# A change to a kernel

A Trainium2 kernel in Tile. Each change is traced through the code before it is run; then its result is given, and at the end why.

## The inputs

From the reference program:

~~~python
D_MODEL = 1024
BATCH = 1
SEQ = 1024
DEPTH = 1
DEC_BATCH = 8
DEC_SEQ = 1
PAST_LEN = 2048
PAGE_SIZE = 128
MIX_WIDTH = 2 * D_MODEL
SSD_WIDTH = MIX_WIDTH // 2
SSD_HEAD_DIM = 64
SSD_HEADS = SSD_WIDTH // SSD_HEAD_DIM
SSD_GROUPS = 4
SSD_HEADS_PER_GROUP = SSD_HEADS // SSD_GROUPS
SSD_STATE = 128
SSD_CHUNK = 128
CONV_W = 4
CONV_DIM = SSD_WIDTH + 2 * SSD_GROUPS * SSD_STATE
ATT_WIDTH = MIX_WIDTH // 4
ATT_HEAD_DIM = 64
ATT_HEADS = ATT_WIDTH // ATT_HEAD_DIM
DILATED_PAIRS = ((128, 1), (512, 4), (2048, 16))
MAX_WINDOW = 2048
ATT_BLOCK = 128
ROPE_THETA = 500000.0
ROPE_DIM = ATT_HEAD_DIM // 4
MEM_LEN = 256
CROSS_WIDTH = MIX_WIDTH // 4
CROSS_HEADS = 4
CROSS_HEAD_DIM = CROSS_WIDTH // CROSS_HEADS
NORM_EPS = 1e-6
N_IN = 2 * SSD_WIDTH + 2 * SSD_GROUPS * SSD_STATE + SSD_HEADS + 4 * ATT_WIDTH + 2 * CROSS_WIDTH
kernel_name = 'hymba_ssd_dilated_swa_memxattn_step'
F32 = jnp.float32
~~~

The reference program's inputs, by name, type and shape:

~~~text
x_prompt: float32 [1, 1024, 1024]
x_sample: float32 [8, 1, 1024]
mem_prompt: float32 [1, 256, 1024]
cache_win_k: float32 [1, 8, 2048, 8, 64]
cache_win_v: float32 [1, 8, 2048, 8, 64]
cache_mem_k: float32 [1, 8, 256, 4, 128]
cache_mem_v: float32 [1, 8, 256, 4, 128]
state_conv: float32 [1, 8, 3, 2048]
state_ssm: float32 [1, 8, 16, 64, 128]
pos_sample: int32 [8, 1]
ln_g: float32 [1, 1024]
w_in: float32 [1, 1024, 6160]
conv_w: float32 [1, 4, 2048]
conv_b: float32 [1, 2048]
dt_bias: float32 [1, 16]
a_log: float32 [1, 16]
d_skip: float32 [1, 16]
ssd_norm_g: float32 [1, 1024]
mem_norm_g: float32 [1, 1024]
w_mem_kv: float32 [1, 1024, 1024]
w_out: float32 [1, 2048, 1024]
final_norm_g: float32 [1024]
~~~

## The kernel

This version passes the check below. Parts that the changes do not touch are left out, as marked.

~~~python
import math
from collections import deque
from contextlib import ExitStack
import numpy as np
import concourse.bass as bass
import concourse.tile as tile
from concourse import mybir
from concourse._compat import with_exitstack
F32 = mybir.dt.float32
F32R = mybir.dt.float32r
I32 = mybir.dt.int32
AF = mybir.ActivationFunctionType
ALU = mybir.AluOpType
AX = mybir.AxisListType
PSUM = bass.MemoryType.PSUM
DRAM = bass.MemoryType.DRAM
P = 128
D = 1024
S = 1024
NB = 8
NT = S // P
KT = D // P
TOK = S + NB
CH = TOK // 3
EPS = 1e-6
BIG = 1.0e30
HUGE = 3.0e38
C_Z, C_X, C_B, C_C, C_DT = 0, 1024, 2048, 2560, 3072
C_Q, C_K, C_V, C_GA, C_QC, C_GC = 3088, 3600, 4112, 4624, 5136, 5648
@with_exitstack
def hybrid_step(ctx: ExitStack, tc: tile.TileContext, i, o, dbg=None):
    nc = tc.nc
    PE, ACT, DVE, POOL, SP = nc.tensor, nc.scalar, nc.vector, nc.gpsimd, nc.sync
    const = ctx.enter_context(tc.tile_pool(name="const", bufs=1))
    dram = ctx.enter_context(tc.tile_pool(name="dram", bufs=1, space=DRAM))
    phase = {}
    def psum_phase(name, **bufs):
        if phase:
            phase["guard"].__exit__(None, None, None)
        phase["guard"] = tc.tile_pool(name="psum" + name, bufs=1, space=PSUM, reuse_waits="tile")
        phase["pool"], phase["bufs"] = phase["guard"].__enter__(), bufs
    def bank(tag, name):
        return phase["pool"].tile([P, 512], F32, tag=tag, name=name, bufs=phase["bufs"][tag])
    psum_phase("A", acc=4, tp=2, o=2)
    def load(name, shape, dt=F32, src=None, pool=const):
        t = pool.tile(shape, dt, tag=name, name=name)
        SP.dma_start(t, i[name] if src is None else src)
        return t
    def as32(ap):
        return ap.bitcast(F32)
    def split(h, l, src, hi=ACT, lo=POOL, mid=None):
        if hi is ACT:
            ACT.copy(h, src)
        else:
            hi.tensor_copy(h, src)
        lo.tensor_tensor(l, src, as32(h), op=ALU.subtract)
    ident = load("ident", [P, P])
    identr = const.tile([P, P], F32R, tag="identr", name="identr")
    ACT.copy(identr, ident)
    nhalf = const.tile([P, 1], F32, tag="nhalf", name="nhalf")
    POOL.memset(nhalf, -0.5)
    def rstd(out, ss, n, scale, eps):
        POOL.tensor_scalar(out, ss, scale, eps, op0=ALU.mult, op1=ALU.add)
        POOL.tensor_tensor(out, out, nhalf[:n], op=ALU.pow)
    guards = {}
    def open_pool(name, side="left"):
        guards[name] = tc.tile_pool(name=name, bufs=1, side=side, reuse_waits="tile")
        return guards[name].__enter__()
    def close_pool(*names):
        for name in names:
            guards.pop(name).__exit__(None, None, None)
# ... lines 72 to 74 left out
    def add(name, prepare, work):
        fill.append([name, prepare, work, None])
    def spend(ns):
        now[0] += ns
        for b in list(background):
            if now[0] >= b[0]:
                wait = next(b[1], None)
                if wait is None:
                    background.remove(b)
                else:
                    b[0] = now[0] + wait
# ... lines 86 to 99 left out
    def until(name):
        while name not in finished:
            if not step():
                assert name in finished, name
    def drain():
        while step():
            pass
    def drive(main, ratio):
        owed = 0.0
        for ns in main:
            owed += -ns if ns < 0 else ns * ratio
            if ns > 0:
                spend(ns)
            while owed > 0:
                ns = step()
                if not ns:
                    owed = 0.0
                owed -= ns
    def later(ns, work):
        background.append([now[0] + ns, work])
    def settle():
        while background:
            b = min(background)
            now[0] = max(now[0], b[0])
            spend(0)
    small = ctx.enter_context(tc.tile_pool(name="small", bufs=1))
    sm_ = lambda shape, tag: small.tile(shape, F32, tag=tag, name=tag)
# ... lines 127 to 129 left out
    cat_d = dram.tile([2, NT, P, 8, P], F32, tag="cat_d", name="cat_d")
    z_d = dram.tile([8, P, S], F32, tag="z_d", name="z_d")
    hp_ = open_pool("hpool", "right")
    hTh = hp_.tile([P, KT, TOK], F32R, tag="hTh", name="hTh")
    hTl = hp_.tile([P, KT, TOK], F32R, tag="hTl", name="hTl")
# ... lines 135 to 139 left out
    def wpiece(name, src, n, dst=None):
        raw = wp_.tile([P, 2, 512], F32, tag="raw", name="raw_" + name, bufs=3)
        for ap, off in src:
            SP.dma_start(raw[:, :, off:off + ap.shape[1]], ap.rearrange("(k p) n -> p k n", p=P))
        h = wp_.tile([P, 2, 512], F32R, tag="wh", name="wh_" + name, bufs=6)
        l = wp_.tile([P, 2, 512], F32R, tag="wl", name="wl_" + name, bufs=6)
        split(h[:, :, :n], l[:, :, :n], raw[:, :, :n], lo=DVE)
        return h, l
    def wslot(name, cols, w=None):
        w = i["w_in"] if w is None else w
        out = []
        for j in range(4):
            off, src = 0, []
            for c0, n in cols:
                src.append((w[256 * j:256 * j + 256, c0:c0 + n], off))
                off += n
            out.append(wpiece(f"{name}{j}", src, off))
        return out
    def tok_major(ps, slot, xh, xl, n=512):
        for kt in range(KT):
            wh, wl = (t[:, kt % 2, :n] for t in slot[kt // 2])
            a, b = xh(kt), xl(kt)
            PE.matmul(ps, lhsT=a, rhs=wh, start=(kt == 0), stop=False)
            PE.matmul(ps, lhsT=a, rhs=wl, start=False, stop=False)
            PE.matmul(ps, lhsT=b, rhs=wh, start=False, stop=(kt == KT - 1))
    def fslot(name, c0, n=P, w=None):
        raw = w2_.tile([P, KT, P], F32, tag="fraw", name="raw_" + name, bufs=2)[:, :, :n]
        SP.dma_start(raw, (i["w_in"] if w is None else w)[:, c0:c0 + n].rearrange("(k p) n -> p k n", p=P))
        h = w2_.tile([P, KT, P], F32R, tag="fwh", name="wh_" + name, bufs=2)[:, :, :n]
        l = w2_.tile([P, KT, P], F32R, tag="fwl", name="wl_" + name, bufs=2)[:, :, :n]
        split(h, l, raw)
        return h, l
    q_d = dram.tile([S, 512], F32, tag="q_d", name="q_d")
    def gain(name, pool):
        t = pool.tile([P, D], F32, tag="gain", name=name)
        SP.dma_start(t, i[name].unsqueeze(0).to_broadcast([P, D]))
        return t
    def norm_T(pool, name, src, n, g, dh, dl):
        x = pool.tile([P, D], F32, tag="x", name="x_" + name, bufs=2)[:n]
        SP.dma_start(x, src)
        xs = pool.tile([P, D], F32, tag="xs", name="xs_" + name, bufs=2)[:n]
        ss = pool.tile([P, 1], F32, tag="ss", name="ss_" + name, bufs=2)[:n]
        ACT.activation(xs, x, AF.Square, accum_out=ss)
        rs = pool.tile([P, 1], F32, tag="rs", name="rs_" + name, bufs=2)[:n]
# ... lines 184 to 193 left out
    def rope(out, x, n, c, s, eng):
        t = xp_.tile([P, 4, 8, 8], F32, tag="ropet", name="ropet", bufs=2)[:n]
        cb, sb = (v.unsqueeze(1).to_broadcast([n, 8, 8]) for v in (c, s))
        x1, x2 = x[:, :, 0:8], x[:, :, 8:16]
        eng.tensor_tensor(t[:, 0], x1, cb, op=ALU.mult)
        eng.tensor_tensor(t[:, 1], x2, sb, op=ALU.mult)
        eng.tensor_tensor(t[:, 2], x2, cb, op=ALU.mult)
        eng.tensor_tensor(t[:, 3], x1, sb, op=ALU.mult)
        eng.tensor_tensor(out[:, :, 0:8], t[:, 0], t[:, 1], op=ALU.subtract)
        eng.tensor_tensor(out[:, :, 8:16], t[:, 2], t[:, 3], op=ALU.add)
    pos = load("pos_sample", [NB, 1], I32, pool=xc_)
    inv = load("inv", [NB, 8], src=i["inv"].unsqueeze(0).to_broadcast([NB, 8]), pool=xc_)
    posf = xc_.tile([NB, 1], F32, tag="posf", name="posf")
    DVE.tensor_copy(posf, pos)
    ang = xc_.tile([NB, 8], F32, tag="ang", name="ang")
    DVE.tensor_scalar(ang, inv, posf, None, op0=ALU.mult)
    turn = xc_.tile([NB, 8], F32, tag="turn", name="turn")
    turni = xc_.tile([NB, 8], I32, tag="turni", name="turni")
# ... lines 212 to 214 left out
    red = xc_.tile([NB, 8], F32, tag="red", name="red")
# ... lines 216 to 220 left out
    for sign in (1.0, -1.0):
        over = xc_.tile([NB, 8], F32, tag=f"over{sign}", name="over")
# ... lines 223 to 225 left out
    sin_s = xc_.tile([NB, 8], F32, tag="sin_s", name="sin_s")
    cos_s = xc_.tile([NB, 8], F32, tag="cos_s", name="cos_s")
    halfpi = xc_.tile([NB, 1], F32, tag="halfpi", name="halfpi")
    POOL.memset(halfpi, math.pi / 2)
    ACT.activation(sin_s, red, AF.Sin)
    neg = xc_.tile([NB, 8], F32, tag="neg", name="neg")
# ... lines 232 to 234 left out
    def norm_chunk(T):
        cs = slice(T * P, T * P + P) if T < NT else slice(S, TOK)
        src = i["x_prompt"][cs] if T < NT else i["x_sample"]
        norm_T(xp_, f"{T}", src, cs.stop - cs.start, ln_g, hTh[:, :, cs], hTl[:, :, cs])
    norm_chunk(0)
    qs_d = dram.tile([NB, 512], F32, tag="qs_d", name="qs_d")
    for name, c0, out, row in (("q", C_Q, q_d, qs_d), ("k", C_K, o["win_k"], o["win_k_s"]), ("v", C_V, o["win_v"], o["win_v_s"])):
        slot = wslot(name, [(c0, 512)])
        for T in range(NT + 1):
            if name == "q" and T < NT:
                norm_chunk(T + 1)
            n = P if T < NT else NB
            cs = slice(T * P, T * P + n)
            ps = bank("acc", f"{name}{T}")[:n]
            tok_major(ps, slot, lambda kt: hTh[:, kt, cs], lambda kt: hTl[:, kt, cs])
            t = xp_.tile([P, 512], F32, tag="qkv", name=f"{name}sb{T}", bufs=2)[:n]
            DVE.tensor_copy(t, ps)
            if name != "v":
                c, s = (cos[:, T], sin[:, T]) if T < NT else (cos_s, sin_s)
                v = t.rearrange("p (h d) -> p h d", h=8)
                rope(v, v, n, c, s, POOL)
            SP.dma_start(out[cs] if T < NT else row, t)
    def memory_kv():
        mth = xp_.tile([P, KT, 256], F32R, tag="mth", name="mth")
        mtl = xp_.tile([P, KT, 256], F32R, tag="mtl", name="mtl")
        mem_g = gain("mem_norm_g", xp_)
        for m in range(2):
            ms = slice(m * P, (m + 1) * P)
            norm_T(xp_, f"m{m}", i["mem_prompt"][ms], P, mem_g, mth[:, :, ms], mtl[:, :, ms])
        for f in range(8):
            wh, wl = fslot(f"m{f}", P * f, w=i["w_mem_kv"])
            ps = bank("acc", f"mem{f}")[:, :256]
            for kt in range(KT):
                PE.matmul(ps, lhsT=wh[:, kt], rhs=mth[:, kt], start=(kt == 0), stop=False)
                PE.matmul(ps, lhsT=wl[:, kt], rhs=mth[:, kt], start=False, stop=False)
                PE.matmul(ps, lhsT=wh[:, kt], rhs=mtl[:, kt], start=False, stop=(kt == KT - 1))
            t = xp_.tile([P, 256], F32, tag="mkv", name=f"mkv{f}", bufs=2)
            DVE.tensor_copy(t, ps)
            SP.dma_start(o["mem_k" if f < 4 else "mem_v"][:, f % 4], t)
    memory_kv()
    close_pool("xpool", "xcpool", "wpool")
    def feature_tile(name, c0, done, m=P):
        def work(wh, wl):
            for c in range(3):
                ps = bank("acc", f"{name}_{c}")[:m, :CH]
                cs = slice(c * CH, (c + 1) * CH)
                for kt in range(KT):
                    PE.matmul(ps, lhsT=wh[:, kt], rhs=hTh[:, kt, cs], start=(kt == 0), stop=False)
                    PE.matmul(ps, lhsT=wl[:, kt], rhs=hTh[:, kt, cs], start=False, stop=False)
                    PE.matmul(ps, lhsT=wh[:, kt], rhs=hTl[:, kt, cs], start=False, stop=(kt == KT - 1))
                    if kt == KT - 1:
                        done(ps, c, cs)
                    yield 437.0
        add(name, lambda: fslot(name, c0, m), lambda slot: work(*slot))
    def gate(acc_of, kt, gs, name):
        def done(ps, c, cs):
            t = gp_.tile([P, CH], F32, tag="gt", name=f"gt_{name}{c}", bufs=2)
            g = gp_.tile([P, CH], F32, tag="gg", name=f"gg_{name}{c}", bufs=2)
            ACT.activation(t, ps, AF.Tanh, scale=0.5)
            DVE.scalar_tensor_tensor(g, t, 1.0, ps, op0=ALU.add, op1=ALU.mult)
            n = min(cs.stop, S) - cs.start
            acc = acc_of()
            v = acc[:, cs.start:cs.start + n]
            DVE.scalar_tensor_tensor(v, v, 0.5, g[:, :n], op0=ALU.mult, op1=ALU.mult)
            if n < CH:
                POOL.tensor_scalar(gs, g[:, n:], 0.5, None, op0=ALU.mult)
                SP.dma_start(cat_d[0, :, :, kt].rearrange("t p n -> p t n"), acc.rearrange("p (t n) -> p t n", n=P))
        return done
    def z_tile(f):
        zs_ = []
        def done(ps, c, cs):
            if c == 0:
                zs_.append(gp_.tile([P, S], F32, tag="z", name=f"z{f}"))
            z = zs_[0]
            t = gp_.tile([P, CH], F32, tag="gt", name=f"tz{f}{c}", bufs=2)
            ACT.activation(t, ps, AF.Tanh, scale=0.5)
            n = min(cs.stop, S) - cs.start
            DVE.scalar_tensor_tensor(z[:, cs.start:cs.start + n], t[:, :n], 1.0, ps[:, :n], op0=ALU.add, op1=ALU.mult)
            if n < CH:
                DVE.scalar_tensor_tensor(zs[:, f], t[:, n:], 1.0, ps[:, n:], op0=ALU.add, op1=ALU.mult)
                SP.dma_start(z_d[f], z)
        feature_tile(f"z{f}", C_Z + P * f, done)
    def sample_attention(b_, name, H, sets, q_rows, rows_k, rows_v, scale, new, out):
        hd, R = 512 // H, NB * H
        t_ = lambda shape, tag, bufs=1: b_.tile(shape, F32, tag=tag, name=tag + name, bufs=bufs)
        sc = t_([P, sets, NB, H], "sc")
        for b in range(NB):
            qb = t_([P, 512], "qb")
            SP.dma_start(qb, q_rows[b:b + 1].to_broadcast([P, 512]))
            for s_ in range(sets):
                kt, pr = t_([P, 512], "kt", 3), t_([P, 512], "pr", 2)
                SP.dma_start(kt, rows_k(b, s_))
                POOL.tensor_tensor(pr, kt, qb, op=ALU.mult)
                DVE.tensor_reduce(sc[:, s_, b], pr.rearrange("p (h d) -> p h d", h=H), axis=AX.X, op=ALU.add)
        yield 1300.0 * sets * NB + 4000
        W = sets * P + (NB if new else 0)
        st = t_([R, W], "st")
        for s_ in range(sets):
            tp = bank("tp", f"sT{name}{s_}")
            PE.transpose(tp[:R, :P], sc[:, s_].rearrange("p b h -> p (b h)"), ident)
            DVE.tensor_copy(st[:, s_ * P:(s_ + 1) * P], tp[:R, :P])
        if new:
# ... lines 337 to 362 left out
        tp = bank("tp", f"sP{name}")
# ... lines 364 to 371 left out
        om = [t_([P, 512], "pr", 2) for _ in range(2)]
        order = [(g, s_, c) for g in range(2) for s_ in range(sets) for c in range(4)]
        tiles = {}
        def load_v(n):
            if n < len(order):
                g, s_, c = order[n]
                tiles[n] = t_([P, 512], "kt", 3)
                SP.dma_start(tiles[n], rows_v(4 * g + c, s_))
        for n in range(3):
            load_v(n)
        yield 3000.0
        for n, (g, s_, c) in enumerate(order):
            b, rr = 4 * g + c, slice(32 * c, 32 * c + H)
            if s_ == 0 and c == 0:
                POOL.memset(om[g], 0.0)
                ob = bank("o", f"so{name}{g}")
            PE.matmul(ob[rr], lhsT=pt[:, s_, b * H:(b + 1) * H], rhs=tiles.pop(n), start=(s_ == 0),
                      stop=(s_ == sets - 1 and not new), skip_group_check=True)
            load_v(n + 3)
            if s_ == sets - 1:
                if new:
                    PE.matmul(ob[rr], lhsT=pt[:NB, sets, b * H:(b + 1) * H], rhs=vn, start=False, stop=True, skip_group_check=True)
                DVE.tensor_tensor(om[g][rr], ob[rr], hm[rr], op=ALU.mult)
            yield 1200.0
        yield 2000.0
        fo = bank("tp", f"sfo{name}")
        for g in range(2):
            for f in range(4):
                PE.matmul(fo[:, (f * 2 + g) * 4:(f * 2 + g) * 4 + 4], lhsT=om[g][:, f * P:(f + 1) * P], rhs=sb4, start=True, stop=True, skip_group_check=True)
        DVE.tensor_copy(out, fo[:, :32].rearrange("p (f b) -> p f b", b=NB))
    psum_phase("B", acc=2, sc=2, tp=2, o=2)
    wk, wv, ck, cv = (i["cache_" + n] for n in ("win_k", "win_v", "mem_k", "mem_v"))
    dil = (1, 4, 16)
    win = lambda a: lambda b, s_: a[b, 2048 - 128 * dil[s_]:2048:dil[s_]]
    ca_ = [open_pool("cacc"), open_pool("cacc01")]
    sa_ = open_pool("saw")
    later(0, sample_attention(sa_, "w", 8, 3, qs_d, win(wk), win(wv), 0.125, (o["win_k_s"], o["win_v_s"], 3.0), oAs))
    cp_ = open_pool("cpool")
    CS = 128 ** -0.5
    mkh = cp_.tile([P, 4, 256], F32R, tag="mkh", name="mkh")
    mkl = cp_.tile([P, 4, 256], F32R, tag="mkl", name="mkl")
    mvs = cp_.tile([P, 2, 4, P], F32, tag="mvs", name="mvs")
    q_c, cacc = {}, {}
    def q_tile(c):
        def done(ps, n, cs):
            if n == 0:
                q_c[c] = [cp_.tile([P, S], F32R, tag=t, name=f"{t}{c}", bufs=2) for t in ("qch", "qcl")]
            qh, ql = q_c[c]
            e = min(cs.stop, S) - cs.start
            split(qh[:, cs.start:cs.start + e], ql[:, cs.start:cs.start + e], ps[:, :e], lo=DVE)
            if e < CH:
                DVE.tensor_copy(qcs[:, c], ps[:, e:])
        feature_tile(f"qc{c}", C_QC + P * c, done)
    def cross_attention():
        units = [(c, b, t) for c in range(4) for b in range(2) for t in range(2)]
        ps, pts, N = {}, {}, len(units)
        for n in range(N + 3):
            if n < N:
                c, b, t = units[n]
                until(f"qc{c}")
                qh, ql = q_c[c]
                sc = bank("sc", f"csc{n}")
                mx = cp_.tile([P, 3, 2], F32, tag="cmx", name=f"cmx{n}", bufs=4)
                p = ps[n] = cp_.tile([P, 2, 256], F32, tag="cp", name=f"cp{n}", bufs=4)
                for k in range(2):
                    T = 4 * b + 2 * t + k
                    v, cs = sc[:, 256 * k:256 * k + 256], slice(T * P, (T + 1) * P)
                    PE.matmul(v, lhsT=qh[:, cs], rhs=mkh[:, c], start=True, stop=False)
                    PE.matmul(v, lhsT=ql[:, cs], rhs=mkh[:, c], start=False, stop=False)
                    PE.matmul(v, lhsT=qh[:, cs], rhs=mkl[:, c], start=False, stop=True)
                DVE.tensor_reduce(mx[:, 0], sc.rearrange("p (k n) -> p k n", k=2), axis=AX.X, op=ALU.max)
                DVE.tensor_scalar(mx[:, 1], mx[:, 0], -CS, None, op0=ALU.mult)
                for k in range(2):
                    ACT.activation(p[:, k], sc[:, 256 * k:256 * k + 256], AF.Exp, scale=CS, bias=mx[:, 1, k:k + 1], accum_out=mx[:, 2, k:k + 1])
                DVE.reciprocal(mx[:, 2], mx[:, 2])
                for k in range(2):
                    DVE.tensor_scalar(p[:, k], p[:, k], mx[:, 2, k:k + 1], None, op0=ALU.mult)
                yield 640.0
            if 2 <= n < N + 2:
                c, b, t = units[n - 2]
                if t == 0:
                    pts[c, b] = cp_.tile([P, 2, 512], F32, tag="cpt", name=f"cpt{c}{b}", bufs=2)
                tp = bank("tp", f"cpT{n}").rearrange("p (m q) -> p m q", m=2)
                p = ps.pop(n - 2)
                for k in range(2):
                    for m in range(2):
                        PE.transpose(tp[:, m, k * P:(k + 1) * P], p[:, k, m * P:(m + 1) * P], ident)
                ACT.copy(pts[c, b][:, :, 256 * t:256 * t + 256], tp)
                yield 436.0
            if n >= 3 and units[n - 3][2] == 1:
# ... lines 462 to 466 left out
                if b == 0:
                    cacc[c] = ca_[c < 2].tile([P, S], F32, tag="cacc", name=f"cacc{c}", bufs=2)
                ACT.copy(cacc[c][:, 512 * b:512 * b + 512], ob)
                if b == 1:
                    finished.add(f"cross{c}")
                yield 1716.0
    def sample_cross(b_):
        qc_d = dram.tile([NB, 512], F32, tag="qc_d", name="qc_d")
        tp = bank("tp", "qcT")
        for c in range(4):
            PE.transpose(tp[:NB, c * P:(c + 1) * P], qcs[:, c], ident)
        qcr = b_.tile([NB, 512], F32, tag="qcr", name="qcr")
        DVE.tensor_copy(qcr, tp[:NB])
        SP.dma_start(qc_d, qcr)
        mem = lambda a: lambda b, s_: a[b, s_ * P:(s_ + 1) * P]
        yield from sample_attention(b_, "m", 4, 2, qc_d, mem(ck), mem(cv), CS, None, oXs)
    for c in range(4):
        q_tile(c)
    sam_ = open_pool("sam")
    for f in range(8):
        t = cp_.tile([P, 256], F32, tag="mkr", name=f"mkr{f}", bufs=2)
        SP.dma_start(t, o["mem_k" if f < 4 else "mem_v"][:, f % 4])
        if f < 4:
            split(mkh[:, f], mkl[:, f], t)
        else:
            if f == 4:
                until("qc0")
            tp = bank("tp", f"mvT{f}")
            for m in range(2):
                PE.transpose(tp[:, m * P:(m + 1) * P], t[:, m * P:(m + 1) * P], ident)
            ACT.copy(mvs[:, :, f - 4], tp[:, :256].rearrange("p (m d) -> p m d", m=2))
    gates = lambda c: feature_tile(f"gc{c}", C_GC + P * c, gate(lambda: cacc[c], 4 + c, gsX[:, c], f"x{c}"))
    for c in range(2):
        gates(c)
    def b1_main():
        started = False
        for ns in cross_attention():
            yield ns
            if not started and "qc3" in finished:
                started = True
                later(0, sample_cross(sam_))
    drive(b1_main(), 1.3)
    drain()
    settle()
    close_pool("sam", "cpool", "saw", "cacc01")
    psum_phase("B2", acc=2, sc=3, tp=2, o=1)
    ap_ = open_pool("apool")
    mask1, mask3 = load("mask1", [P, 256], pool=ap_), load("mask3", [P, P], pool=ap_)
    ml_d = dram.tile([4, 96, P], F32, tag="ml_d", name="ml_d")
    w_d = dram.tile([4, 3, 2, S], F32, tag="w_d", name="w_d")
    aacc = {}
    def window_attention(hp):
        hs = slice(hp * P, (hp + 1) * P)
        big = lambda tag, dt=F32, bufs=1: ap_.tile([P, S], dt, tag=tag, name=f"{tag}_{hp}", bufs=bufs)
        q2, kk = [big(f"q2{h}", F32R) for h in range(2)], [big(f"kk{h}", F32R) for h in range(2)]
        kl = big("kl", F32R)
        win_k, win_v = o["win_k"][:, hs], o["win_v"][:, hs]
        for c in range(2):
            rows = slice(512 * c, 512 * c + 512)
            qt = ap_.tile([P, 4, 2, 64], F32, tag="qt", name=f"qt_{hp}{c}")
            kt = ap_.tile([P, 4, 2, 64], F32, tag="kt", name=f"kt_{hp}{c}")
            SP.dma_start(qt, q_d[rows, hs].rearrange("(c p) (h d) -> p c h d", p=P, h=2))
            SP.dma_start(kt, win_k[rows].rearrange("(c p) (h d) -> p c h d", p=P, h=2))
            qs4 = ap_.tile([P, 4, 4, 64], F32R, tag="qs4", name=f"qs4_{hp}{c}")
            ks4 = ap_.tile([P, 4, 2, 2, 64], F32R, tag="ks4", name=f"ks4_{hp}{c}")
            kls = ap_.tile([P, 4, 2, 64], F32R, tag="kls", name=f"kls_{hp}{c}")
            ACT.copy(qs4[:, :, 0:4:3], qt)
            DVE.tensor_tensor(qs4[:, :, 1:3], qt, as32(qs4[:, :, 0:4:3]), op=ALU.subtract)
            ACT.copy(ks4.rearrange("p c h t d -> p (c h) t d"),
                     kt.rearrange("p c h d -> p (c h) d").unsqueeze(2).to_broadcast([P, 8, 2, 64]))
            POOL.tensor_tensor(kls, kt, as32(ks4[:, :, :, 0]), op=ALU.subtract)
            yield -3000.0
            qv, kv, lv = (t.rearrange(s) for t, s in ((qs4, "p c b d -> p c (b d)"), (ks4, "p c h t d -> p c h (t d)"), (kls, "p c h d -> p c (h d)")))
            for dst, src in ((q2[0], lambda b: qv[:, b, 0:P]), (kk[0], lambda b: kv[:, b, 0]), (kl, lambda b: lv[:, b]),
                             (q2[1], lambda b: qv[:, b, P:2 * P]), (kk[1], lambda b: kv[:, b, 1])):
                tp = bank("tp", f"qkT_{hp}{c}")
                for b in range(4):
                    PE.transpose(tp[:, b * P:(b + 1) * P].bitcast(F32R), src(b), identr)
                ACT.copy(dst[:, rows], tp)
                yield 250.0
        v1, v2, v3 = (ap_.tile([P, 8, P], F32, tag=f"v{n}", name=f"v{n}_{hp}") for n in range(3))
        SP.dma_start(v1, win_v.rearrange("(b p) d -> p b d", p=P))
        for b in range(2):
            SP.dma_start(v2[:, 4 * b:4 * b + 4], win_v[512 * b:512 * b + 512].rearrange("(p r) d -> p r d", r=4))
        SP.dma_start(v3, win_v.rearrange("(p r) d -> p r d", r=8))
        ml = ap_.tile([P, 2, 2, 3, 8], F32, tag="ml", name=f"ml_{hp}")
        acc = [big("acc1", bufs=2), big("acc2"), big("acc3")]
        aacc[hp] = acc[0]
        units = []
        for T in range(8):
            units.append((0, T, slice(128 * T, 128 * T + 128), slice(128 * max(T - 1, 0), 128 * T + 128),
                          [(v1, t) for t in range(max(T - 1, 0), T + 1)]))
        for b in range(2):
            for r in range(4):
                units.append((1, r * 2 + b, slice(512 * b + r, 512 * b + 512, 4), slice(r, 512 * b + 512, 4),
                              [(v2, 4 * t + r) for t in range(b + 1)]))
        for r in range(8):
            units.append((2, r, slice(r, S, 8), slice(r, S, 8), [(v3, r)]))
        halves = [slice(64 * h, 64 * h + 64) for h in range(2)]
        ps, pts, ob, N = {}, {}, None, len(units)
        for n in range(N + 4):
            if n < N:
                pair, u, qsl, ksl, vts = units[n]
                w = len(vts) * P
                sc = bank("sc", f"sc_{hp}{n}").rearrange("p (h k) -> p h k", h=2)
                mask = mask3 if pair == 2 else mask1[:, 256 - w:]
                for h in range(2):
                    PE.matmul(sc[:, h, :w], lhsT=q2[h][:, qsl], rhs=kk[h][:, ksl], start=True, stop=False)
                    PE.matmul(sc[:, h, :w], lhsT=q2[h][halves[h], qsl], rhs=kl[halves[h], ksl], start=False, stop=True)
                    sm = ap_.tile([P, 256], F32, tag="sm", name=f"sm_{hp}{n}{h}", bufs=6)[:, :w]
                    mx, den = ml[:, 0, h, pair, u:u + 1], ml[:, 1, h, pair, u:u + 1]
                    DVE.tensor_tensor_reduce(out=sm, in0=sc[:, h, :w], in1=mask, scale=-0.125, scalar=HUGE,
                                             op0=ALU.add, op1=ALU.min, accum_out=mx)
                    p = ps[n, h] = ap_.tile([P, 256], F32, tag="p", name=f"p_{hp}{n}{h}", bufs=6)
                    ACT.activation(p[:, :w], sm, AF.Exp, scale=-1.0, bias=mx, accum_out=den)
                yield 430.0
            if 2 <= n < N + 2:
                k = len(units[n - 2][4])
                tp = bank("tp", f"pT_{hp}{n}").rearrange("p (h k) -> p h k", h=2)
                pt = pts[n - 2] = ap_.tile([P, 2, 256], F32, tag="pt", name=f"pt_{hp}{n}", bufs=3)
                for h in range(2):
                    p = ps.pop((n - 2, h))
                    for t in range(k):
                        PE.transpose(tp[:, h, t * P:(t + 1) * P], p[:, t * P:(t + 1) * P], ident)
                DVE.tensor_copy(pt[:, :, :k * P], tp[:, :, :k * P])
                yield 218.0 * k
            if n >= 4:
                m = n - 4
# ... lines 595 to 597 left out
                for t, (v, b) in enumerate(vts):
                    for h in range(2):
                        PE.matmul(ob[halves[h], m % 4], lhsT=v[:, b, halves[h]], rhs=pt[:, h, t * P:(t + 1) * P],
                                  start=(t == 0), stop=(t == len(vts) - 1), skip_group_check=True)
                if m % 4 == 3:
                    g = m // 4 % 2
                    if pair == 0:
                        dst = acc[0][:, 512 * g:512 * g + 512].rearrange("p (b q) -> p b q", b=4)
                    elif pair == 1:
                        dst = acc[1][:, 512 * g:512 * g + 512].rearrange("p (q r) -> p r q", r=4)
                    else:
                        dst = acc[2].rearrange("p (q r) -> p r q", r=8)[:, 4 * g:4 * g + 4]
                    ACT.copy(dst, ob)
                yield 268.0 * len(vts)
        tp = bank("tp", f"mlT_{hp}")
        PE.transpose(tp[:96, :P], ml.rearrange("p a h r u -> p (a h r u)"), ident)
        mlT = ap_.tile([96, P], F32, tag="mlT", name=f"mlT_{hp}", bufs=1)
        DVE.tensor_copy(mlT, tp[:96, :P])
        SP.dma_start(ml_d[hp], mlT)
        rb = ap_.tile([16, 2, 3, P], F32, tag="rb", name=f"rb_{hp}", bufs=1)
        for a in range(2):
            src = ml_d[hp, a * 48:(a + 1) * 48].rearrange("(h r u) n -> r h (u n)", h=2, r=3)
            SP.dma_start(rb[:, a, 0], src[0].rearrange("h (t n) -> h t n", t=8))
            for h in range(2):
                SP.dma_start(rb[8 * h:8 * h + 8, a, 1], src[1, h].rearrange("(r t m) -> t r m", r=4, t=8))
                SP.dma_start(rb[8 * h:8 * h + 8, a, 2], src[2, h].rearrange("(r t m) -> t r m", r=8, t=8))
        nat = ap_.tile([16, 2, 3, P], F32, tag="nat", name=f"nat_{hp}", bufs=1)
        POOL.tensor_copy(nat[:, :, 0], rb[:, :, 0])
# ... lines 626 to 628 left out
        mm = ap_.tile([16, P], F32, tag="mm", name=f"mm_{hp}", bufs=1)
        wt = ap_.tile([16, 3, P], F32, tag="wt", name=f"wt_{hp}", bufs=1)
        DVE.tensor_tensor(mm, nat[:, 0, 0], nat[:, 0, 1], op=ALU.min)
        DVE.tensor_tensor(mm, mm, nat[:, 0, 2], op=ALU.min)
        bc = lambda t: t.unsqueeze(1).to_broadcast([16, 3, P])
        DVE.tensor_tensor(wt, bc(mm), nat[:, 0], op=ALU.subtract)
        ACT.activation(wt, wt, AF.Exp)
        DVE.tensor_tensor(nat[:, 1], wt, nat[:, 1], op=ALU.mult)
        DVE.tensor_tensor(mm, nat[:, 1, 0], nat[:, 1, 1], op=ALU.add)
        DVE.tensor_tensor(mm, mm, nat[:, 1, 2], op=ALU.add)
        DVE.reciprocal(mm, mm)
        DVE.tensor_tensor(wt, wt, bc(mm), op=ALU.mult)
        SP.dma_start(w_d[hp].rearrange("r h (t n) -> (h t) r n", t=8), wt)
        for r in range(3):
            wb = ap_.tile([P, S], F32, tag="wb", name=f"wb_{hp}{r}")
            SP.dma_start(wb, w_d[hp, r].unsqueeze(1).to_broadcast([2, 64, S]))
            (DVE if r == 0 else POOL).tensor_tensor(acc[r], acc[r], wb, op=ALU.mult)
        DVE.tensor_tensor(acc[0], acc[0], acc[1], op=ALU.add)
        DVE.tensor_tensor(acc[0], acc[0], acc[2], op=ALU.add)
        finished.add(f"att{hp}")
    for c in range(2, 4):
        gates(c)
    order = (("z0", "z1"), ("z2", "ga0", "z3"), ("z4", "ga1", "z5"), ("z6", "ga2", "z7"))
    for hp in range(4):
        for name in order[hp]:
            n = int(name[-1])
            if name[0] == "z":
                z_tile(n)
            else:
                feature_tile(name, C_GA + P * n, gate(lambda n=n: aacc[n], n, gsA[:, n], f"a{n}"))
        drive(window_attention(hp), 1.4)
    feature_tile("ga3", C_GA + P * 3, gate(lambda: aacc[3], 3, gsA[:, 3], "a3"))
    drain()
    DVE.tensor_tensor(catAXs[:, :4], oAs, gsA, op=ALU.mult)
    DVE.tensor_tensor(catAXs[:, 4:], oXs, gsX, op=ALU.mult)
    close_pool("apool", "cacc", "gp")
    psum_phase("C", acc=2, sc=2, tp=2, o=2)
    cs2_ = ctx.enter_context(tc.tile_pool(name="catS2", bufs=1, reuse_waits="tile"))
    c2_ = lambda shape, tag: cs2_.tile(shape, F32, tag=tag, name=tag)
    xsr, dts, nega, dsk = c2_([P, 16, NB], "xsr"), c2_([NB, 16], "dts"), c2_([P, 16], "nega"), c2_([P, 8], "dsk")
    ng = load("ssd_norm_g", [P, 8], pool=cs2_)
    cw, cb = load("conv_w", [P, 16, 4], pool=cs2_), load("conv_b", [P, 16], pool=cs2_)
    tri = load("tri", [P, P], pool=cs2_)
    ones = c2_([P, P], "ones")
    sc_ = open_pool("scpool")
    dp_ = open_pool("dpool")
    one = lambda shape, tag, dt=F32: sc_.tile(shape, dt, tag=tag, name=tag)
    tmp = lambda shape, tag, dt=F32: dp_.tile(shape, dt, tag=tag, name=tag)
    for h in range(2):
        SP.dma_start(dsk[64 * h:64 * h + 64], i["d_skip"].rearrange("(t h) -> h t", h=2)[h].unsqueeze(0).to_broadcast([64, 8]))
    POOL.tensor_scalar(cw, cw, 0.5, None, op0=ALU.mult)
    POOL.tensor_scalar(cb, cb, 0.5, None, op0=ALU.mult)
    POOL.memset(ones, 1.0)
    sel = load("sel", [32, 16], pool=dp_)
    selr = one([32, 16], "selr", F32R)
    ACT.copy(selr, sel)
    dtb = tmp([P, 16], "dtb")
    SP.dma_start(dtb, i["dt_bias"].unsqueeze(0).to_broadcast([P, 16]))
# ... lines 687 to 689 left out
    dtT = tmp([16, TOK], "dtT")
    feature_tile("dt", C_DT, lambda ps, c, cs: DVE.tensor_copy(dtT[:, cs], ps), 16)
    drain()
    u = tmp([P, 9, 16], "dtu")
    tp = bank("tp", "dtt")
    for T in range(9):
        n = P if T < 8 else NB
        PE.transpose(tp[:n, 16 * T:16 * T + 16], dtT[:, T * P:T * P + n], ident[:16, :16])
    POOL.memset(u[:, 8], 0.0)
# ... lines 699 to 717 left out
    DVE.tensor_tensor(adt, dt[:, :8], nega.unsqueeze(1).to_broadcast([P, 8, 16]), op=ALU.mult)
    flat = lambda t: t.rearrange("p t h -> p (t h)")
    cs_p, tot_p = bank("sc", "cs_p"), bank("sc", "tot_p")
    PE.matmul(cs_p[:, :P], lhsT=tri, rhs=flat(adt), start=True, stop=True)
    PE.matmul(tot_p[:, :P], lhsT=ones, rhs=flat(adt), start=True, stop=True)
    acs = one([P, 8, 16], "acs")
    dtd = one([P, 8, 16], "dtd")
# ... lines 725 to 731 left out
    split(ac2[:, :, 0], ac2[:, :, 1], acs)
    rows = one([32, S], "rows", F32R)
    for b in range(2):
        tp = bank("tp", f"rows{b}")
        for T in range(4):
            PE.transpose(tp[:32, T * P:(T + 1) * P].bitcast(F32R), ac2[:, 4 * b + T].rearrange("p a h -> p (a h)"), identr)
        DVE.tensor_copy(rows[:, 512 * b:512 * b + 512], tp[:32])
    close_pool("dpool")
    sp_ = open_pool("spool")
    cvp = one([P, 16, 3], "cvp")
    ss_d = dram.tile([4, S], F32, tag="ss_d", name="ss_d")
    rs_d = dram.tile([4, S], F32, tag="rs_d", name="rs_d")
    def conv_tile(ft, pool, key):
        state = []
        def done(ps, c, cs):
            if c == 0:
                state.append(cv_.tile([P, 3 + TOK], F32, tag="xb", name=f"xb{ft}", bufs=2))
                POOL.memset(state[0][:, 0:3], 0.0)
            xb = state[0]
            ACT.copy(xb[:, 3 + cs.start:3 + cs.stop], ps)
            if c < 2:
                return
            POOL.tensor_copy(cvp[:, ft], xb[:, S:S + 3])
            POOL.tensor_copy(xsr[:, ft], xb[:, 3 + S:])
            xc = xconv[key] = pool.tile([P, S], F32, tag=key[0], name=f"xc{ft}")
# ... lines 757 to 759 left out
            for b in range(2):
                half = slice(512 * b, 512 * b + 512)
                t = cv_.tile([P, 512], F32, tag="tanh", name=f"th{ft}{b}")
                ACT.activation(t, xc[:, half], AF.Tanh)
# ... lines 764 to 766 left out
    def conv_group(g):
        pool = (cv_, cvB_)[g % 2]
        for key, ft in (("xB", 8 + g), ("x0", 2 * g), ("xC", 12 + g), ("x1", 2 * g + 1)):
            conv_tile(ft, pool, (key, g))
    def ssd_group(g):
# ... lines 772 to 774 left out
        for f in (2 * g, 2 * g + 1):
            zt[f] = sp_.tile([P, S], F32, tag="zt", name=f"zt{f}", bufs=3)
            SP.dma_start(zt[f], z_d[f])
        hs = slice(4 * g, 4 * g + 4)
        bc64 = lambda t, n=4: t.unsqueeze(2).to_broadcast([P, n, 64])
        cols = lambda T: slice(T * P, (T + 1) * P)
        halves = [slice(512 * b, 512 * b + 512) for b in range(2)]
        xds, xes, bts, sts, cbms, ms, cxs, st = {}, {}, {}, {}, {}, {}, {}, None
        for k in range(12):
            if k < 8:
# ... lines 785 to 789 left out
                xds[T] = sp_.tile([P, 4, 64], F32, tag="xdt", name=f"xdt{g}{T}", bufs=8)
                DVE.tensor_tensor(xds[T], x4, bc64(dt[:, T, hs]), op=ALU.mult)
                xes[T] = sp_.tile([P, 4, 64], F32, tag="xdd", name=f"xdd{g}{T}", bufs=2)
                DVE.tensor_tensor(xes[T], x4, bc64(dtd[:, T, hs]), op=ALU.mult)
                bts[T] = sp_.tile([P, P], F32, tag="bt", name=f"bt{g}{T}", bufs=2)
                ACT.copy(bts[T], tp[:, 256:384])
                yield 327.0
            if k in (1, 5):
                b = k // 4
                cbp = bank("sc", f"cb{g}{b}")
                for T in range(4):
                    c = cols(4 * b + T)
                    PE.matmul(cbp[:, cols(T)], lhsT=Bt[:, c], rhs=Ct[:, c], start=True, stop=True)
                cbms[b] = sp_.tile([P, 4, P], F32, tag="cbm", name=f"cbm{g}{b}", bufs=2)
                DVE.tensor_tensor(cbms[b], cbp.rearrange("p (t l) -> p t l", t=4), tri.unsqueeze(1).to_broadcast([P, 4, P]), op=ALU.mult)
                yield 872.0
            if 2 <= k < 10:
                u = k - 2
                b, h = u // 4, u % 4
                ab = bank("sc", f"ab{g}{u}")
                PE.matmul(ab, lhsT=selr[:, 4 * g + h:4 * g + h + 1].to_broadcast([32, P]), rhs=rows[:, halves[b]], start=True, stop=True)
                m = ms[u] = sp_.tile([P, 4, P], F32, tag="m", name=f"m{g}{u}", bufs=3)
                for T in range(4):
# ... lines 813 to 815 left out
                cx = cxs[u] = sp_.tile([P, 512], F32, tag="cx", name=f"cx{g}{u}", bufs=3)
                ACT.activation(cx, ab, AF.Exp)
                POOL.tensor_tensor(cx, cx, Ct[:, halves[b]], op=ALU.mult)
                yield 213.0
            if 1 <= k < 9:
                T = k - 1
                sts[T] = st
                sn = bank("tp", f"sn{g}{T}")[:, :256]
                PE.matmul(sn, lhsT=bts.pop(T), rhs=xes.pop(T).rearrange("p h d -> p (h d)"), start=True, stop=True)
                new = sp_.tile([P, 4, 64], F32, tag="st", name=f"st{g}{T}", bufs=8)
                sn4 = sn.rearrange("p (h d) -> p h d", h=4)
                if st is None:
                    DVE.tensor_copy(new, sn4)
                else:
                    stc = sp_.tile([P, 4, 64], F32, tag="stc", name=f"stc{g}{T}")
# ... lines 831 to 834 left out
            if k >= 4:
# ... lines 836 to 838 left out
                if j == 0:
                    yb = bank("o", f"y{g}{u}")
                m, cx, o_ = ms.pop(u), cxs.pop(u), slice(64 * j, 64 * j + 64)
                for n in range(4):
                    T = 4 * b + n
                    off = sts[T] is not None
                    PE.matmul(yb[o_, cols(n)], lhsT=xds[T][:, h], rhs=m[:, n], start=True, stop=not off, skip_group_check=True)
                    if off:
                        PE.matmul(yb[o_, cols(n)], lhsT=sts[T][:, h], rhs=cx[:, cols(n)], start=False, stop=True, skip_group_check=True)
                if j == 1:
                    f = 2 * g + jp
                    yt = sp_.tile([P, 512], F32, tag="yt", name=f"yt{g}{u}")
                    DVE.scalar_tensor_tensor(yt, xt[jp][:, halves[b]], dsk[:, f:f + 1], yb, op0=ALU.mult, op1=ALU.add)
                    POOL.tensor_tensor(zt[f][:, halves[b]], zt[f][:, halves[b]], yt, op=ALU.mult)
                yield 1000.0
        tp = bank("tp", f"fin{g}")
        for k in range(2):
            PE.transpose(tp[:, cols(k)], st[:, 2 * k:2 * k + 2].rearrange("p h d -> p (h d)"), ident)
        so = sp_.tile([P, 256], F32, tag="so", name=f"so{g}", bufs=1)
        ACT.copy(so, tp[:, :256])
        SP.dma_start(o["ssm"][256 * g:256 * g + 256].rearrange("(k p) n -> p k n", p=P), so.rearrange("p (k n) -> p k n", k=2))
        sqs = {}
        for b in range(2):
            for f in range(2):
                sqs[b, f] = sp_.tile([P, 512], F32, tag="sq", name=f"sq{g}{b}{f}", bufs=4)
# ... lines 864 to 866 left out
        for b in range(2):
            for f in range(2):
                for k in range(2):
                    r = 64 * b + 32 * k
                    PE.matmul(nb[r:r + 1, :256], lhsT=ones[:, 0:1], rhs=sqs[b, f][:, 256 * k:256 * k + 256], start=(f == 0), stop=(f == 1), skip_group_check=True)
        yield 1000.0
        sr = sp_.tile([P, 256], F32, tag="sr", name=f"sr{g}", bufs=1)
        for r in range(0, P, 32):
            ACT.copy(sr[r:r + 1], nb[r:r + 1, :256])
        SP.dma_start(ss_d[g].rearrange("(a n) -> a n", a=4), sr[0:P:32])
        rs = sp_.tile([P, 8], F32, tag="rs", name=f"rs{g}", bufs=1)
        SP.dma_start(rs, ss_d[g].rearrange("(p n) -> p n", n=8))
        POOL.tensor_scalar(rs, rs, 1.0 / 256, 4 * EPS, op0=ALU.mult, op1=ALU.add)
        POOL.tensor_tensor(rs, rs, nhalf.to_broadcast([P, 8]), op=ALU.pow)
        SP.dma_start(rs_d[g].rearrange("(p n) -> p n", n=8), rs)
        for b in range(2):
            half = slice(512 * b, 512 * b + 512)
            rb = sp_.tile([P, 512], F32, tag="rsb", name=f"rsb{g}{b}", bufs=1)
            SP.dma_start(rb, rs_d[g, half].unsqueeze(0).to_broadcast([P, 512]))
# ... lines 886 to 893 left out
    for g in range(3):
        conv_group(g + 1)
        drive(ssd_group(g), 1.9)
        drain()
    SP.dma_start(o["conv"], cvp)
# ... lines 899 to 902 left out
    yo = [op1.tile([P, D], F32, tag=f"yo{T}", name=f"yo{T}") for T in range(N1)]
    pieces = {}
    def out_piece(stage, half, q):
        r0 = 1024 * (1 - stage) + 256 * q
        raw = ow.tile([P, 2, 512], F32, tag="oraw", name=f"oraw{stage}{half}{q}", bufs=2)
        SP.dma_start(raw, i["w_out"][r0:r0 + 256, 512 * half:512 * half + 512].rearrange("(k p) n -> p k n", p=P))
        wh = ow.tile([P, 2, 512], F32R, tag="owh", name=f"owh{stage}{half}{q}", bufs=8)
        wl = ow.tile([P, 2, 512], F32R, tag="owl", name=f"owl{stage}{half}{q}", bufs=8)
        split(wh, wl, raw)
        pieces[half, q] = wh, wl
    def out_chunk(stage, T, fin=None):
        n = P if T < NT else NB
        cs = slice(T * P, T * P + n)
        def prepare():
            xh = ow.tile([P, 8, P], F32R, tag="oxh", name=f"oxh{stage}{T}", bufs=2)[:, :, :n]
            xl = ow.tile([P, 8, P], F32R, tag="oxl", name=f"oxl{stage}{T}", bufs=2)[:, :, :n]
            if stage == 0:
                SP.dma_start(yo[T][:n], i["x_prompt"][cs] if T < NT else i["x_sample"])
            if T < NT:
                ct = ow.tile([P, 8, P], F32, tag="oct", name=f"oct{stage}{T}", bufs=2)
                SP.dma_start(ct, cat_d[stage, T])
            else:
                ct = catSs if stage else catAXs
            split(xh, xl, ct, lo=DVE)
            return xh, xl
        def work(xh, xl):
            y = yo[T][:n]
            for half in range(2):
                ps = bank("acc", f"op{stage}{T}{half}")[:n]
                for kt in range(8):
                    wh, wl = (t[:, kt % 2] for t in pieces[half, kt // 2])
                    PE.matmul(ps, lhsT=xh[:, kt], rhs=wh, start=(kt == 0), stop=False)
                    PE.matmul(ps, lhsT=xh[:, kt], rhs=wl, start=False, stop=False)
                    PE.matmul(ps, lhsT=xl[:, kt], rhs=wh, start=False, stop=(kt == 7))
                    if kt == 7:
                        hs = slice(512 * half, 512 * half + 512)
                        DVE.tensor_tensor(y[:, hs], y[:, hs], ps, op=ALU.add)
                    yield 640.0
            if stage == 1:
                ss = fin.tile([P, 2], F32, tag="oss", name=f"oss{T}", bufs=2)[:n]
                for half in range(2):
                    sq = fin.tile([P, 512], F32, tag="osq", name=f"osq{T}{half}", bufs=2)[:n]
# ... lines 945 to 947 left out
                DVE.scalar_tensor_tensor(y, y, ss[:, 0:1], fg[:n], op0=ALU.mult, op1=ALU.mult)
                SP.dma_start(o["y"][cs] if T < NT else o["y_s"], y)
        add(f"out{stage}{T}", prepare, lambda x: work(*x))
    for half in range(2):
        for q in range(4):
            out_piece(0, half, q)
    for T in range(N1):
        out_chunk(0, T)
    drive(ssd_group(3), 1.9)
    close_pool("convB", "spool", "scpool")
    def sample_ssm(b_):
        t_ = lambda shape, tag, bufs=1: b_.tile(shape, F32, tag=tag, name=tag, bufs=bufs)
# ... lines 960 to 964 left out
        u, t = t_([P, 16, NB], "svu"), t_([P, 16, NB], "svt")
        bc = lambda ap: ap.to_broadcast([P, 16, NB])
        DVE.tensor_tensor(u, xsr, bc(cw[:, :, 3:4]), op=ALU.mult)
        DVE.tensor_tensor(u, u, bc(cb.unsqueeze(2)), op=ALU.add)
# ... lines 969 to 973 left out
        xs_d = dram.tile([NB, 2048], F32, tag="xs_d", name="xs_d")
        dt_d = dram.tile([NB, 16], F32, tag="dt_d", name="dt_d")
        y_d = dram.tile([NB, 1024], F32, tag="y_d", name="y_d")
# ... lines 977 to 1017 left out
        tp = bank("tp", "ysT")
# ... lines 1019 to 1031 left out
        POOL.tensor_tensor(rs, rs, nhalf.unsqueeze(2).to_broadcast([P, 4, NB]), op=ALU.pow)
# ... lines 1033 to 1037 left out
    yo += [op2.tile([P, D], F32, tag=f"yo{T}", name=f"yo{T}") for T in range(N1, NT + 1)]
# ... lines 1039 to 1055 left out
IN_SHAPES = ["x_prompt", "x_sample", "mem_prompt", "cache_win_k", "cache_win_v", "cache_mem_k", "cache_mem_v",
             "state_conv", "state_ssm", "pos_sample", "ln_g", "w_in", "conv_w", "conv_b", "dt_bias", "a_log",
             "d_skip", "ssd_norm_g", "mem_norm_g", "w_mem_kv", "w_out", "final_norm_g"]
OUTS = {
# ... lines 1060 to 1063 left out
def feature_tiles(a):
    a = a.reshape(a.shape[:-1] + (a.shape[-1] // P, P))
    return np.ascontiguousarray(np.moveaxis(a, (-1, -2), (0, 1)))
def arrays_in(inp):
# ... lines 1068 to 1088 left out
    row = np.arange(P) % 32
# ... lines 1090 to 1094 left out
    out["sel"] = np.tile(np.eye(16, dtype=np.float32), (2, 1))
    return {n: np.ascontiguousarray(v) for n, v in out.items()}
def kernel(**inputs):
# ... lines 1098 to 1101 left out
    i = {n: nc.dram_tensor(n, a.shape, mybir.dt.from_np(a.dtype), kind="ExternalInput").ap() for n, a in arrays.items()}
    o = {n: nc.dram_tensor("o_" + n, s, F32, kind="ExternalOutput").ap() for n, s in OUTS.items()}
# ... lines 1104 to 1119 left out
~~~

## The check

Each version is built for the chip and then run in the instruction-level simulator with its race detector on. The run must end, and the outputs must be finite and agree with the reference within bounds. A version can fail by a data race, a semaphore race, a deadlock, NaN or inf, wrong values, a read of memory that it has not written, or a refusal by the build. The simulator fills memory that was never written with NaN and refuses most reads of bytes that still belong to an earlier tile. Tile gives a tile its slot at its first write; tiles of one tag take their slots in the order in which the code first writes them, while other ready work may be reordered; a deadlock over slots is found when the kernel is built. The race detector takes semaphore waits and drains, with what follows from them, as order. Queue order serves between TensorE's matmuls and transposes, except in the row-tile case below; on another engine it does not order a compute instruction's write after an earlier compute instruction's read, whatever the distance. It also counts as data races, when nothing orders them, two engines on one PSUM bank and 32-partition quadrant, reads included; two matmuls from different row tiles of one tiling mode into one bank and quadrant; and two Pool instructions in which different Q7 cores both read or both write the same 16 partitions, the cores being counted from each operand's start partition. A wait on an engine's compute instruction covers its earlier compute instructions. Most reads of SBUF or PSUM bytes last written under another tensor's name are refused, padding included.

## Change 1, to the kernel above

~~~diff
--- before.py
+++ after.py
@@ -515,11 +515,14 @@
     ml_d = dram.tile([4, 96, P], F32, tag="ml_d", name="ml_d")
     w_d = dram.tile([4, 3, 2, S], F32, tag="w_d", name="w_d")
     aacc = {}
+    kl, halves = [], [slice(64 * h, 64 * h + 64) for h in range(2)]
+    for h in range(2):
+        kl.append(ap_.tile([P, S], F32R, tag=f"kl{h}", name=f"kl{h}"))
+        POOL.memset(as32(kl[h][halves[1 - h]]), 0.0)
     def window_attention(hp):
         hs = slice(hp * P, (hp + 1) * P)
         big = lambda tag, dt=F32, bufs=1: ap_.tile([P, S], dt, tag=tag, name=f"{tag}_{hp}", bufs=bufs)
         q2, kk = [big(f"q2{h}", F32R) for h in range(2)], [big(f"kk{h}", F32R) for h in range(2)]
-        kl = big("kl", F32R)
         win_k, win_v = o["win_k"][:, hs], o["win_v"][:, hs]
         for c in range(2):
             rows = slice(512 * c, 512 * c + 512)
@@ -537,12 +540,16 @@
             POOL.tensor_tensor(kls, kt, as32(ks4[:, :, :, 0]), op=ALU.subtract)
             yield -3000.0
             qv, kv, lv = (t.rearrange(s) for t, s in ((qs4, "p c b d -> p c (b d)"), (ks4, "p c h t d -> p c h (t d)"), (kls, "p c h d -> p c (h d)")))
-            for dst, src in ((q2[0], lambda b: qv[:, b, 0:P]), (kk[0], lambda b: kv[:, b, 0]), (kl, lambda b: lv[:, b]),
+            for dst, src in ((q2[0], lambda b: qv[:, b, 0:P]), (kk[0], lambda b: kv[:, b, 0]), (None, lambda b: lv[:, b]),
                              (q2[1], lambda b: qv[:, b, P:2 * P]), (kk[1], lambda b: kv[:, b, 1])):
                 tp = bank("tp", f"qkT_{hp}{c}")
                 for b in range(4):
                     PE.transpose(tp[:, b * P:(b + 1) * P].bitcast(F32R), src(b), identr)
-                ACT.copy(dst[:, rows], tp)
+                if dst is None:
+                    for h in range(2):
+                        ACT.copy(kl[h][halves[h], rows], tp[halves[h]])
+                else:
+                    ACT.copy(dst[:, rows], tp)
                 yield 250.0
         v1, v2, v3 = (ap_.tile([P, 8, P], F32, tag=f"v{n}", name=f"v{n}_{hp}") for n in range(3))
         SP.dma_start(v1, win_v.rearrange("(b p) d -> p b d", p=P))
@@ -562,7 +569,6 @@
                               [(v2, 4 * t + r) for t in range(b + 1)]))
         for r in range(8):
             units.append((2, r, slice(r, S, 8), slice(r, S, 8), [(v3, r)]))
-        halves = [slice(64 * h, 64 * h + 64) for h in range(2)]
         ps, pts, ob, N = {}, {}, None, len(units)
         for n in range(N + 4):
             if n < N:
@@ -572,7 +578,8 @@
                 mask = mask3 if pair == 2 else mask1[:, 256 - w:]
                 for h in range(2):
                     PE.matmul(sc[:, h, :w], lhsT=q2[h][:, qsl], rhs=kk[h][:, ksl], start=True, stop=False)
-                    PE.matmul(sc[:, h, :w], lhsT=q2[h][halves[h], qsl], rhs=kl[halves[h], ksl], start=False, stop=True)
+                    PE.matmul(sc[:, h, :w], lhsT=q2[h][:, qsl], rhs=kl[h][:, ksl], start=False, stop=True)
+                for h in range(2):
                     sm = ap_.tile([P, 256], F32, tag="sm", name=f"sm_{hp}{n}{h}", bufs=6)[:, :w]
                     mx, den = ml[:, 0, h, pair, u:u + 1], ml[:, 1, h, pair, u:u + 1]
                     DVE.tensor_tensor_reduce(out=sm, in0=sc[:, h, :w], in1=mask, scale=-0.125, scalar=HUGE,
@@ -648,7 +655,7 @@
         finished.add(f"att{hp}")
     for c in range(2, 4):
         gates(c)
-    order = (("z0", "z1"), ("z2", "ga0", "z3"), ("z4", "ga1", "z5"), ("z6", "ga2", "z7"))
+    order = (("z0",), ("z1", "z2", "ga0"), ("z3", "z4", "ga1"), ("z5", "z6", "ga2", "z7"))
     for hp in range(4):
         for name in order[hp]:
             n = int(name[-1])
@@ -656,7 +663,7 @@
                 z_tile(n)
             else:
                 feature_tile(name, C_GA + P * n, gate(lambda n=n: aacc[n], n, gsA[:, n], f"a{n}"))
-        drive(window_attention(hp), 1.4)
+        drive(window_attention(hp), 1.1)
     feature_tile("ga3", C_GA + P * 3, gate(lambda: aacc[3], 3, gsA[:, 3], "a3"))
     drain()
     DVE.tensor_tensor(catAXs[:, :4], oAs, gsA, op=ALU.mult)
~~~

### Trace

1. The hunks, in order.
- Hunk 1: `kl` becomes two persistent [128, 1024] F32R tiles `kl0`, `kl1` in `apool`. Pool zeroes the opposite half of each through `as32`. `halves` moves to the outer scope.
- Hunk 1 also removes the per-`hp` tile `big("kl", F32R)`.
- Hunk 2: the `lv` transposes in a `tp` bank are evacuated by two ACT copies of 64 partitions each, into `kl[h][halves[h], rows]`.
- Hunk 3: the local `halves` is removed.
- Hunk 4: the second score matmul contracts over 128 partitions, with `q2[h][:, qsl]` and `kl[h][:, ksl]`. The h loop is split, so all four matmuls come before the DVE work on bank `sc`.
- Hunk 5: the filler order of z and ga tiles changes.
- Hunk 6: the `drive` ratio goes from 1.4 to 1.1.

2. The layout of `q2`. `ACT.copy(qs4[:, :, 0:4:3], qt)` puts hi0 in slot 0 and hi1 in slot 3. The subtract into `qs4[:, :, 1:3]` puts lo0 in slot 1 and lo1 in slot 2. `q2[0]` is columns 0:128 transposed, so partitions 0-63 hold hi0 and 64-127 hold lo0. `q2[1]` is columns 128:256, so partitions 0-63 hold lo1 and 64-127 hold hi1. `lv` transposed gives klo0 on partitions 0-63 and klo1 on 64-127.

3. Does the wider matmul give the same sum? For h=0, `kl[0]` holds klo0 on 0-63, and `halves[1]` (64-127) is zeroed. The product is hi0·klo0 + lo0·0. For h=1, `kl[1]` holds zero on 0-63 and klo1 on 64-127, which gives lo1·0 + hi1·klo1. Both equal the old terms. lo0 and lo1 are finite differences of written data, so the zeros bring in no NaN.

4. Is every byte of `kl[h]` written before it is read? The memset covers 64 partitions × 1024 columns. The copies cover the other 64 partitions: c=0 writes columns 0-511 and c=1 writes 512-1023. Both c trips finish before the unit loop. The key slices are 0:128 (T=0), 768:1024 (T=7), `slice(3, 1024, 4)` and `slice(7, 1024, 8)`, all inside the tile. The `as32` view is the same tile, so the name check is met.

5. Reuse across `hp`. The tiles now persist, so the copies of hp=1 overwrite data that the matmuls of hp=0 read. This is a write after read within one tile, from PE to ACT, and Tile records it from the tile's access history. The zero halves are never written again. The removed per-`hp` tile carried only a slot-reuse wait, and this dependency takes its place.

6. Are the Pool memsets a Q7 race? They write `kl0` partitions 64-127 and `kl1` partitions 0-63, which share no 16-partition block. Each 16-partition block of these bytes is written by one of the two memsets only, so the two do not collide with each other; another Pool instruction that writes partitions 64-127 from start partition 0, such as the subtract into `kls`, is not ruled out by this. The later slot owners come after `close_pool("apool", ...)` with `reuse_waits="tile"`. The operand is SBUF, which GpSimd may write, and start partitions 64 and 0 are quadrant starts.

7. Is an fp32 memset into an F32R matmul operand legal? Every other printed F32R tile is produced by an engine op whose output is typed F32R (`ACT.copy(identr, ident)`, `split`), and `as32` was used only for reads. Here the write goes through the F32 view and a float32r matmul then reads those bytes. The Trainium skill does not say whether the build requires a rounding producer for float32r. The value 0.0 is exact in either type, so the numbers are safe. A builder check on the producer's dtype remains an open risk that the printed lines cannot close.

8. The two ACT copies. They read `tp[0:64]` and `tp[64:128]` of one bank, on the same engine, after four PE transposes, with input and output starting on the same partition. No second engine reads that bank. The next PE write to the slot (tag `tp`, bufs=2) waits for the release, which follows both copies.

9. The `sc` bank. h=0 uses columns 0-255 and h=1 uses 256-511 of one bank. The order is now: M1 (h0, start), M2 (h0, accumulate), M3 (h1, start), M4 (h1, accumulate). The Trainium skill page "PSUM — Partial Sum Buffer" states that a first matmul clears the written bits of the whole bank on its quadrants but leaves the data. M3 clears the bits of h0 only after M2 has closed that group, and MATMULs complete in program order. The h0 sums stay intact for DVE, and M4 adds onto the bits M3 set.

10. Row tiles. Before, the two 64-row matmuls sat in different row tiles, separated by the DVE read of h0 and the wait of M3 on it. The loop split removes that wait. All four matmuls now have K=128 and start at partition 0, so they share one row tile and queue order serves. DVE reads both halves after M4 through Tile's bank tracking. ACT reads `sm` in SBUF, not the bank.

11. The split loop's slots. `sm` (bufs=6) and `p` (bufs=6) are written in the same order as before. At trip n, the `p` tiles of units n-2, n-1 and n are live, six in all, and n-2 is transposed in the same trip. `sc` has bufs=3 and PSUM stays at 2+3+2+1 = 8 banks.

12. The filler order. `ga0` is added before `drive(window_attention(1))`, `ga1` before hp=2, `ga2` before hp=3 and `ga3` after. Each gate therefore runs after its `aacc[n]` is complete. z0 to z7 each appear once.

13. Can the slower ratio deadlock `acc1` (bufs=2)? `acc1` of hp=2 takes the slot of hp=0 and is first written at m=3 (n=7). It is enough that the last `done` of `ga0` is traced before that. A feature tile costs 24 × 437 = 10488 ns.
- Budget per `hp`: 6000 from the negative yields, plus 1.1 × (2500 + 24×430 + 35×218 + 35×268) = 1.1 × 29830 = 32813, about 38800. The 35 comes from 15 + 12 + 8 key blocks.
- hp=0: the queue holds gc2, gc3 and z0, 31464 ns, so it empties.
- hp=1: z1, z2 and ga0, 31464 ns, done within the budget.
- hp=2: the same load, so `ga1` is done before hp=3 writes.
- hp=3: 41952 ns are queued, and the remainder of z7 goes to `drain()`.
`step` is left out, so its exact accounting is not seen. The margin of about 7300 ns, plus 6000 and more before n=7, is wide.

14. Space. `apool` grows by one [128, 1024] fp32 tile, 4096 bytes per partition. The total cannot be formed, because `gp_`, `w2_` and `small` are declared in omitted lines.

15. Weighing. No fault is certain on the printed lines. Two possible build refusals remain: the extra 4 KiB, and the fp32-view memset feeding a float32r matmul. A slot deadlock ranks below them, given step 13. The riskiest new access is the 128-partition read `kl[h][:, ksl]`, closed by `POOL.memset(as32(kl[h][halves[1 - h]]), 0.0)` together with the two half copies. The version is expected to pass.

Verdict before the run: it passes the check (chance of passing: 72 in 100).

### Result

The version passed the check.

## Why change 1 passed

A near version failed with a data race:

~~~text
PsumBankConflict: PSUM bank conflict (core 0): PE WRITE(sc_00_3342) and the earlier PE WRITE(sc_00_3342) both use PSUM bank 4, partitions 0-31, and nothing orders them: the earlier instruction is PE instruction #1729 and engine PE is only synchronized with PE instructions through #1713. PSUM collision: two Tensor Engine matmuls from different row tiles (stationary operands at SBUF partitions 0 and 64, tiling mode 64x128) write the same PSUM bank quadrant (partitions 0-127 and 0-127) without ordering. The PE array runs different row tiles of one tiling mode concurrently; on trn2 this is NRT error 1004 (PSUM_COLLISION) at 4 or more fp32 columns per matmul and silently wrong sums at 1-2 columns [cut]
~~~

From that version to this one (the hunks that bear on the fault; one other is left out):

~~~diff
--- before.py
+++ after.py
@@ -516,9 +516,12 @@
     w_d = dram.tile([4, 3, 2, S], F32, tag="w_d", name="w_d")
     aacc = {}
+    kl, halves = [], [slice(64 * h, 64 * h + 64) for h in range(2)]
+    for h in range(2):
+        kl.append(ap_.tile([P, S], F32R, tag=f"kl{h}", name=f"kl{h}"))
+        POOL.memset(as32(kl[h][halves[1 - h]]), 0.0)
     def window_attention(hp):
         hs = slice(hp * P, (hp + 1) * P)
         big = lambda tag, dt=F32, bufs=1: ap_.tile([P, S], dt, tag=tag, name=f"{tag}_{hp}", bufs=bufs)
         q2, kk = [big(f"q2{h}", F32R) for h in range(2)], [big(f"kk{h}", F32R) for h in range(2)]
-        kl = big("kl", F32R)
         win_k, win_v = o["win_k"][:, hs], o["win_v"][:, hs]
         for c in range(2):
@@ -538,10 +541,14 @@
             yield -3000.0
             qv, kv, lv = (t.rearrange(s) for t, s in ((qs4, "p c b d -> p c (b d)"), (ks4, "p c h t d -> p c h (t d)"), (kls, "p c h d -> p c (h d)")))
-            for dst, src in ((q2[0], lambda b: qv[:, b, 0:P]), (kk[0], lambda b: kv[:, b, 0]), (kl, lambda b: lv[:, b]),
+            for dst, src in ((q2[0], lambda b: qv[:, b, 0:P]), (kk[0], lambda b: kv[:, b, 0]), (None, lambda b: lv[:, b]),
                              (q2[1], lambda b: qv[:, b, P:2 * P]), (kk[1], lambda b: kv[:, b, 1])):
                 tp = bank("tp", f"qkT_{hp}{c}")
                 for b in range(4):
                     PE.transpose(tp[:, b * P:(b + 1) * P].bitcast(F32R), src(b), identr)
-                ACT.copy(dst[:, rows], tp)
+                if dst is None:
+                    for h in range(2):
+                        ACT.copy(kl[h][halves[h], rows], tp[halves[h]])
+                else:
+                    ACT.copy(dst[:, rows], tp)
                 yield 250.0
         v1, v2, v3 = (ap_.tile([P, 8, P], F32, tag=f"v{n}", name=f"v{n}_{hp}") for n in range(3))
@@ -573,5 +579,5 @@
                 for h in range(2):
                     PE.matmul(sc[:, h, :w], lhsT=q2[h][:, qsl], rhs=kk[h][:, ksl], start=True, stop=False)
-                    PE.matmul(sc[:, h, :w], lhsT=q2[h][halves[h], qsl], rhs=kl[halves[h], ksl], start=False, stop=True)
+                    PE.matmul(sc[:, h, :w], lhsT=q2[h][:, qsl], rhs=kl[h][:, ksl], start=False, stop=True)
                 for h in range(2):
                     sm = ap_.tile([P, 256], F32, tag="sm", name=f"sm_{hp}{n}{h}", bufs=6)[:, :w]
~~~

The change could most easily have broken at the split h loop. In the earlier kernel, the `DVE.tensor_tensor_reduce` read of `sc[:, 0, :w]` stood between the two heads. Tile's bank tracking made the h=1 matmuls wait for that read, and so kept the two 64-row matmuls apart. The split removes that wait.

The near version has the split but keeps `lhsT=q2[h][halves[h], qsl], rhs=kl[halves[h], ksl]`. Its message names two PE writes into `sc_00_3342`, bank 4, with stationary operands at partitions 0 and 64 in tiling mode 64x128. Those are the `halves[0]` and `halves[1]` matmuls. The rule comes from the message and agrees with the Trainium skill page "PSUM — Partial Sum Buffer": matmuls from different row tiles may not write one bank at the same time, and software must order them.

This version uses `lhsT=q2[h][:, qsl], rhs=kl[h][:, ksl]`. All four matmuls then span 128 partitions from partition 0 in one row tile, and queue order serves. `POOL.memset(as32(kl[h][halves[1 - h]]), 0.0)` puts zeros against the extra lo rows, so the sum is unchanged. The two half copies fill the other 64 partitions before the first read. On a chip: not run.

The trace in hindsight. One detail of step 14 is false: the pool `small` is declared in a printed line, `small = ctx.enter_context(tc.tile_pool(name="small", bufs=1))`, and only `gp_` and `w2_` are declared in left-out lines. Step 10 decided the case: it saw that the split drops the DVE wait, and closed the row-tile risk with the 128-partition operands. Steps 3 and 4 closed the values and the coverage of `kl[h]`. Step 15 named the `kl[h]` read as the riskiest access, while the near run puts the live hazard at the `sc` bank of step 10.

The result settles the doubts of steps 7 and 14: the build accepted the memset through `as32` and found room for the extra 4096 bytes. No slot deadlock arose. Step 13 rested on the left-out `step`, and step 14 on pools declared in left-out lines.

To carry over. When a change moves the reader of a PSUM bank out from between matmuls, check whether any two matmuls on that bank and quadrant that no wait or drain now separates, adjacent or not, come from different row tiles of one tiling mode. If a contraction is widened to 128 partitions to avoid this, check that before the first read the added rows of one operand are written with zero and those of the other with finite data.
